# Start positions within 256 bytes for the split weight slots and the FFN activation blocks

A Trainium2 kernel in Tile, reviewed for correctness before it was run.

## The reference

~~~python
import math
import jax, jax.numpy as jnp
from jax import lax
import numpy as np
D_MODEL = 2048
BATCH = 1
SEQ = 512
DEPTH = 1
N_META = 16
ATTN_WIDTH = D_MODEL // 2
CONV_WIDTH = D_MODEL - ATTN_WIDTH
HEAD_DIM = 128
N_ATTN_HEADS = ATTN_WIDTH // HEAD_DIM
CONV_K = 3
D_FF = -(-(8 * D_MODEL) // (3 * 256)) * 256
Q_BLOCK = 128
IN_COLS = 3 * ATTN_WIDTH + 3 * CONV_WIDTH
EPS = 1e-6
kernel_name = "hymba_stickbreak_shortconv_swiglu"
def _rmsnorm(x, g):
    xf = x.astype(jnp.float32)
    y = xf * lax.rsqrt(jnp.mean(xf * xf, axis=-1, keepdims=True) + EPS)
    return (y * g.astype(jnp.float32)).astype(x.dtype)
def _stick_breaking_block(q_blk, k_ctx, v_ctx, q_start):
    nq = q_blk.shape[1]
    nk = k_ctx.shape[1]
    z = jnp.einsum('bqhd,bkhd->bhqk', q_blk.astype(jnp.float32),
                   k_ctx.astype(jnp.float32)) / math.sqrt(HEAD_DIM)
    qpos = q_start + jnp.arange(nq)
    kpos = jnp.arange(nk)
    causal = kpos[None, :] < qpos[:, None]
    log_beta = jax.nn.log_sigmoid(z)
    log_keep = jnp.where(causal, jax.nn.log_sigmoid(-z), 0.0)
    log_pass = lax.cumsum(log_keep, axis=3, reverse=True) - log_keep
    w = jnp.where(causal, jnp.exp(log_beta + log_pass), 0.0)
    o = jnp.einsum('bhqk,bkhd->bqhd', w, v_ctx.astype(jnp.float32))
    return o.astype(q_blk.dtype)
def _stick_breaking_attention(q, k, v):
    bounds = [(0, N_META)] + [(N_META + i * Q_BLOCK, N_META + (i + 1) * Q_BLOCK)
                              for i in range(SEQ // Q_BLOCK)]
    outs = [_stick_breaking_block(q[:, s:e], k[:, :e], v[:, :e], s) for s, e in bounds]
    return jnp.concatenate(outs, axis=1)
def _causal_dwconv(u, w):
    rhs = w[:, None, :].astype(u.dtype)
    return lax.conv_general_dilated(
        u, rhs, window_strides=(1,), padding=[(CONV_K - 1, 0)],
        dimension_numbers=('NWC', 'WIO', 'NWC'), feature_group_count=u.shape[-1])
def setup_inputs(seed: int = 0) -> dict:
    key = jax.random.key(seed)
    ks = jax.random.split(key, 16)
    f32 = jnp.float32
    def gain(k, shape):
        return 1.0 + 0.02 * jax.random.normal(k, shape, f32)
    return {
        "x": jax.random.normal(ks[0], (BATCH, SEQ, D_MODEL), f32),
        "meta_tokens": jax.random.normal(ks[1], (N_META, D_MODEL), f32),
        "g_mix": gain(ks[2], (DEPTH, D_MODEL)),
        "w_in": jax.random.normal(ks[3], (DEPTH, D_MODEL, IN_COLS), f32) * D_MODEL ** -0.5,
        "g_q": gain(ks[4], (DEPTH, HEAD_DIM)),
        "g_k": gain(ks[5], (DEPTH, HEAD_DIM)),
        "conv_w": jax.random.normal(ks[6], (DEPTH, CONV_K, CONV_WIDTH), f32) * CONV_K ** -0.5,
        "g_attn_out": gain(ks[7], (DEPTH, ATTN_WIDTH)),
        "g_conv_out": gain(ks[8], (DEPTH, CONV_WIDTH)),
        "w_out": jax.random.normal(ks[9], (DEPTH, D_MODEL, D_MODEL), f32) * D_MODEL ** -0.5,
        "g_ffn": gain(ks[10], (DEPTH, D_MODEL)),
        "w_gate": jax.random.normal(ks[11], (DEPTH, D_MODEL, D_FF), f32) * D_MODEL ** -0.5,
        "w_up": jax.random.normal(ks[12], (DEPTH, D_MODEL, D_FF), f32) * D_MODEL ** -0.5,
        "w_down": jax.random.normal(ks[13], (DEPTH, D_FF, D_MODEL), f32) * D_FF ** -0.5,
    }
def reference(x, meta_tokens, g_mix, w_in, g_q, g_k, conv_w, g_attn_out, g_conv_out,
              w_out, g_ffn, w_gate, w_up, w_down):
    b = x.shape[0]
    meta = jnp.broadcast_to(meta_tokens.astype(x.dtype)[None], (b, N_META, D_MODEL))
    h = jnp.concatenate([meta, x], axis=1)
    L = h.shape[1]
    for l in range(DEPTH):
        n = _rmsnorm(h, g_mix[l])
        p = n @ w_in[l]
        q, k, v, gb, gc, u = jnp.split(
            p, np.cumsum([ATTN_WIDTH, ATTN_WIDTH, ATTN_WIDTH, CONV_WIDTH, CONV_WIDTH]), axis=-1)
        q = _rmsnorm(q.reshape(b, L, N_ATTN_HEADS, HEAD_DIM), g_q[l])
        k = _rmsnorm(k.reshape(b, L, N_ATTN_HEADS, HEAD_DIM), g_k[l])
        v = v.reshape(b, L, N_ATTN_HEADS, HEAD_DIM)
        o_attn = _stick_breaking_attention(q, k, v).reshape(b, L, ATTN_WIDTH)
        o_conv = gb * _causal_dwconv(gc * u, conv_w[l])
        o = jnp.concatenate([_rmsnorm(o_attn, g_attn_out[l]),
                             _rmsnorm(o_conv, g_conv_out[l])], axis=-1)
        h = h + o @ w_out[l]
        n2 = _rmsnorm(h, g_ffn[l])
        h = h + (jax.nn.silu(n2 @ w_gate[l]) * (n2 @ w_up[l])) @ w_down[l]
    return h[:, N_META:]
_drawn_inputs = setup_inputs
def setup_inputs(seed=0):
    import zlib
    import numpy as np
    out = dict(_drawn_inputs(seed))
    spreads = {}
    factors = {'g_q': 8.0, 'g_k': 8.0, 'g_attn_out': 5.297, 'g_conv_out': 5.618, 'g_ffn': 5.113}
    for name, (base, spread) in spreads.items():
        noise = np.random.default_rng([zlib.crc32(name.encode()), seed]).standard_normal(out[name].shape)
        drawn = base * np.exp(spread * noise) if base else spread * noise
        out[name] = __import__('jax').numpy.asarray(drawn.astype(out[name].dtype))
    for name, factor in factors.items():
        out[name] = (out[name] * factor).astype(out[name].dtype)
    return out
~~~

## The kernel before

This version passed the check below.

Parts that the change does not touch are left out, as marked.

~~~python
import math
from contextlib import ExitStack
import concourse.bass as bass
import concourse.tile as tile
from concourse import mybir
from concourse.masks import make_identity
from concourse._compat import with_exitstack
F32 = mybir.dt.float32
F32R = mybir.dt.float32r
AF = mybir.ActivationFunctionType
ALU = mybir.AluOpType
PSUM = bass.MemoryType.PSUM
P = 128
D = 2048
SEQ = 512
META = 16
L = META + SEQ
HEADS = 8
FF = 5632
KT = D // P
FT = FF // P
CHUNKS = (4, 6, 6, 6)
T2 = SEQ // 2
EPS = 1e-6
Q0 = [0, 112, 240, 368, 496]
@with_exitstack
def hybrid_layer(ctx: ExitStack, tc: tile.TileContext, xT, w_in, w_out, w_gu, w_down, vecs, out):
    nc = tc.nc
    ve, sc, gp, pe = nc.vector, nc.scalar, nc.gpsimd, nc.tensor
    def open_pool(name, bufs=1, **kw):
        return tc.alloc_tile_pool(name=name, bufs=bufs, reuse_waits="tile", **kw)
    keep = ctx.enter_context(tc.tile_pool(name="keep", bufs=1))
    sw = open_pool("sw", side="right")
    npool = open_pool("npool", side="right")
    rpool = open_pool("rpool", side="right")
# ... lines 36 to 40 left out
    n_tmp = [0]
    def t512(cols=SEQ, tag="t", bufs=6):
        n_tmp[0] += 1
        pool = atmp if tag == "r" else tmp
        return pool.tile([P, cols], F32, tag=tag, bufs=bufs, name=f"tmp{n_tmp[0]}")
    def small(name):
        return sm.tile([P, 512], F32, tag="sm", name=name)
    vec = keep.tile([P, 75], F32, name="vec")
    sc.dma_start(vec, vecs)
    sc.preload_act_table_set("natural_log_exp_and_others")
    g_mix, g_ffn = vec[:, 0:16], vec[:, 16:32]
    g_att, g_cnv = vec[:, 32:40], vec[:, 40:48]
    g_q, g_k = vec[:, 48:49], vec[:, 49:50]
    cw = vec[:, 50:74]
    ones = const.tile([P, P], F32, name="ones")
    ve.memset(ones, 1.0)
    one = const.tile([P, 1], F32, name="one")
    ve.memset(one, 1.0)
    warm = small("warm")
    for i in range(10):
        pe.matmul(warm[:, :P], ones, ones, start=True, stop=True)
    ident = const.tile([P, P], F32, name="ident")
    make_identity(nc, ident)
    later = const.tile([P, P], F32, name="later")
    gp.affine_select(
        out=later, in_=ones, pattern=[[-1, P]], compare_op=ALU.is_gt, fill=0.0, base=0,
        channel_multiplier=1,
    )
    ones_r = keep.tile([P, P], F32R, name="ones_r")
    ve.tensor_copy(ones_r, ones)
    gq_s = const.tile([P, 1], F32, name="gq_s")
    ve.tensor_scalar(gq_s, g_q, 1.0 / math.sqrt(P), None, ALU.mult)
    OUT_TILES = [k + 8 * half for k in range(8) for half in (1, 0)]
    CONV_FIRST = 2
    loads, ents, pairs = [], [], []
    def plan_raw(src, n):
        ents.append(("raw", len(loads)))
        loads.append((("raw", len(loads)), n, src))
    def plan_pair(n, srcs, first=False):
        i = len(pairs)
        pairs.append((n, first))
        for q in ("21", "11", "12", "22") if first else ("11", "12", "22", "21"):
            loads.append(((i, q), n, srcs[("11", "12", "21", "22").index(q)]))
        for s in (5, 0, 1, 2, 3, 4, 6) if first else range(7):
            ents.append((i, s))
    def two_down(j, n):
        return 2 * n, [
            w_down[4 * j + m : 4 * j + m + 3 : 2, k, :, : n * P].rearrange("t p c -> p t c") for k in range(2) for m in range(2)
        ]
    def columns(c):
        return [w_in[i, k] for k in range(2) for i in c]
    FIRST = ((0, 2), (2, 4), (4, 8), (8, 12), (12, 16))
    for a, b in FIRST:
        for c in (8, 0):
            plan_raw(w_in[c, a // 8][:, (a % 8) * P : (a % 8 + b - a) * P], b - a)
    for j in range(HEADS):
        for c in (8 + j, j, 16 + j)[0 if j else 2 :]:
            for b in range(2):
                plan_raw(w_in[c, b], 8)
    for j in range(CONV_FIRST):
        for c in (32 + j, 40 + j, 24 + j):
            for b in range(2):
                plan_raw(w_in[c, b], 8)
    for j in range(CONV_FIRST, HEADS, 2):
        for c in ((32 + j, 40 + j), (33 + j, 41 + j), (24 + j, 25 + j)):
            plan_pair(8, columns(c), not pairs)
    for i, b in ((0, 1), (1, 1), (0, 0), (1, 0), *((i, b) for i in range(2, KT - 2) for b in range(2)), (14, 0), (15, 0), (14, 1), (15, 1)):
        plan_raw(w_out[OUT_TILES[i], b], 8)
    conv_pairs = len(pairs)
    for f in range(FT):
        plan_pair(8, [w_gu[n, f, k] for k in range(2) for n in range(2)], not f)
    k0 = CHUNKS[0]
    for j in range(KT // 4):
        plan_pair(*two_down(j, k0))
    for n in CHUNKS[1:]:
        for j in range(KT // 2):
            plan_pair(n, [w_down[2 * j + m, k][:, k0 * P : (k0 + n) * P] for k in range(2) for m in range(2)])
        k0 += n
    EARLY = {loads[i][0]: i for i in range(2 * len(FIRST) + 2)}
    quads, sums, split_w, used, loaded = {}, {}, [], [0], [0]
    sixth = next(n for n, (i, _) in enumerate(ents) if i != "raw" and pairs[i][0] == 6)
    w_buf = sw.tile([P, 6 * 8 * P], F32, name="w_buf")
    s_buf = sw.tile([P, 3 * 2 * 8 * P], F32R, name="s_buf")
    PLACES = (0, 1024, 2048, 3072)
    MOVED = {0: (0,), 1024: (768,), 2048: (1536, 2304), 3072: (3072, 5376)}
    SUMS = {8: (4096, 5120), 6: (3840, 4608)}
    n_sums = [1]
    HEAD_PLACES = [sum(2 * (b - a) * P for a, b in FIRST[:i]) + m * (b - a) * P for i, (a, b) in enumerate(FIRST) for m in range(2)]
    HEAD_PLACES += [4096, 5120]
    def load_at(place):
        key, n, w = loads[loaded[0]]
        loaded[0] += 1
        t = w_buf[:, place : place + n * P]
        quads[key] = t, place, n
        nc.sync.dma_start(t.rearrange("p (t c) -> p t c", t=2) if len(w.shape) == 3 else t, w)
    def done_with(key):
        _, place, n = quads[key]
        if key not in EARLY and loaded[0] < len(loads):
            for p in MOVED[place] if loads[loaded[0]][1] == 6 != n else (place,):
                load_at(p)
    def ahead(e):
        return 3 if e > sixth + 2 else 2
    def split_quad(src, n, turn=False):
        k, slots = (len(split_w) - sixth), 4 if n == 6 else 3
        w = len(range(0, 6144, slots)) // 2
        t = s_buf[:, k % slots * 2 * w :][:, : 2 * w].rearrange("p (a c) -> p a c", a=2)
        hi, lo = (t[:, i, : n * P] for i in range(2))
        sc.copy(hi, src)
        in_turn(ve.tensor_tensor(lo, src, hi.bitcast(F32), ALU.subtract), turn)
        split_w.append((hi, lo, n))
    late = []
    def in_order(inst, on):
        if on:
            tc.stamp_issue_order_token(inst.ins, "third_pair")
    def in_turn(inst, on=True):
        if on:
            tc.stamp_issue_order_token(inst.ins, "first_pairs")
    def add_quads(i, name, a, b, turn=False):
        n = pairs[i][0]
        o = SUMS[n][n_sums[0] % 2]
        n_sums[0] += 1
        sums[name] = w_buf[:, o : o + n * P]
        in_turn(ve.tensor_tensor(sums[name], a, b, ALU.add), turn)
    def prepare():
        i, s = ents[len(split_w)]
        with tc.high_priority():
            if i == "raw":
                split_quad(quads[i, s][0], loads[s][1])
                done_with((i, s))
                return
            n, first = pairs[i]
            second = i == conv_pairs + 1
            b = {q: quads[i, q][0] for q in ("11", "12", "21", "22") if (i, q) in quads}
            def add_t3():
                add_quads(i, "t3", b["12"], b["22"], second)
                done_with((i, "12"))
            def add_last():
                ve.tensor_tensor(sums["t2"], sums["t2"], b["21"], ALU.add)
                done_with((i, "21"))
            if s == 0:
                split_quad(b["11"], n, second)
                add_quads(i, "t1", b["11"], b["12"], second)
                done_with((i, "11"))
            elif s == 1:
                split_quad(sums["t1"], n, second)
                add_quads(i, "t2", sums["t1"], b["22"], second)
                if not first and not second:
                    add_t3()
            elif s == 2:
                split_quad(sums["t2"], n, second)
                if first or second:
                    add_t3()
            elif s == 3:
                split_quad(b["22"], n)
                done_with((i, "22"))
            elif s == 4:
                split_quad(sums["t3"], n)
            elif s == 5:
                split_quad(b["21"], n)
                if not first:
                    add_last()
            else:
                if first:
                    add_last()
                split_quad(sums["t2"], n, i == conv_pairs)
    limit = [len(ents)]
    def next_w():
        i = used[0]
        used[0] += 1
        while len(split_w) < limit[0] and len(split_w) <= i + ahead(len(split_w)):
            prepare()
        return split_w[i]
    waiting = []
    def after(k_tiles, work):
        waiting.append([k_tiles, work])
    def tick():
        for w in waiting:
            w[0] -= 1
        while any(w[0] <= 0 for w in waiting):
            w = next(w for w in waiting if w[0] <= 0)
            waiting.remove(w)
            w[1]()
    def product_steps(parts, acts, n):
        k, last = 0, n - 1
        while k <= last:
            hi, lo, m = next_w()
            for j in range(m):
                wh, wl = hi[:, j * P : (j + 1) * P], lo[:, j * P : (j + 1) * P]
                ah, al = acts[k]
                for ps, a, b in parts:
                    pe.matmul(ps, wh, ah[:, a:b], start=k == 0, stop=False)
# ... lines 232 to 237 left out
            yield
    def product(parts, acts):
        for _ in product_steps(parts, acts, len(acts)):
            pass
    def split(hi, lo, src, eng=ve, turn=False):
# ... lines 243 to 260 left out
    dram = ctx.enter_context(tc.tile_pool(name="dram", bufs=1, space=bass.MemoryType.DRAM))
    accpool = open_pool("accpool")
    xpool = open_pool("xpool", KT, side="right")
    H = L // 2
    n_hl, ROW = [], 2304 // 4
    accs = [pool.tile([P, L], F32, name=f"acc_x{i}") for i, pool in enumerate((rpool, atmp))]
    acc = accs[0]
    ms, r, eps_r2, r2 = accs[1], rpool.tile([P, L], F32, name="r"), accs[1], acc
# ... lines 269 to 278 left out
    def load_x(k):
        xts.append(xpool.tile([P, L], F32, tag="xt", name=f"xt{k}"))
        nc.sync.dma_start(xts[k], xT[k])
    def split_x(k):
        nh, nl = (npool.tile([P, ROW], F32R, tag=f"{t}{k}", name=f"{t}{k}")[:, :L] for t in ("nh", "nl"))
        if k == KT - 1:
            npool.tile([P, 8], F32, name="pad_n")
# ... lines 286 to 296 left out
    pk0 = pp.tile([P, 2, 512], F32, tag="pp", name="pk0")
    pq0 = pp.tile([P, 2, 512], F32, tag="pp", name="pq0")
# ... lines 299 to 301 left out
    ]
    for i, (a, b) in enumerate(FIRST):
        for m in range(2):
            if i or m:
                load_at(HEAD_PLACES[2 * i + m])
            for k in range(len(xts), (a + b) // 2 if m == 0 else b):
                load_x(k)
            if not (i or m):
                load_at(HEAD_PLACES[0])
    for place in HEAD_PLACES[2 * len(FIRST) :]:
        load_at(place)
    limit[0] = 2 * len(FIRST)
    for a, b in FIRST:
        for k in range(a, b):
            split_x(k)
        if b == KT:
            for place in PLACES:
                load_at(place)
            limit[0] = len(ents)
        for step in steps:
            next(step)
# ... lines 323 to 325 left out
    later_r = const.tile([P, P], F32R, name="later_r")
    ve.tensor_copy(later_r, later)
    carry = const.tile([P, P], F32R, name="carry")
# ... lines 329 to 332 left out
    kns = [apool.tile([P, 640], F32, name=f"kn{i}") for i in range(1)]
    for t in kns:
        gp.memset(t[:, L:640], 0.0)
    acc_c = accpool.tile([P, SEQ], F32, name="acc_c")
    acc_a = accpool.tile([P, SEQ], F32, name="acc_a")
    def o_slots(pool, name, n):
        t = pool.tile([P, 2 * n * SEQ], F32R, name=name)
# ... lines 340 to 343 left out
    fc = dram.tile([P, 4, 2, 8, CH], F32R, name="fc")
    def form_blocks(k):
        x4 = stage.tile([P, 4, CH], F32, tag="x4", name=f"x4_{k}")
        st = stage.tile([P, 8 * CH], F32R, tag="st", name=f"st4_{k}").rearrange("p (i a t) -> p i a t", i=4, a=2)
# ... lines 348 to 358 left out
    def stage_out(name):
        t = stage.tile([P, 8 * CH], F32R, tag="st", name=f"st_{name}")[:, : 2 * SEQ].rearrange("p (a t) -> p a t", a=2)
        def store():
            od[name] = dram.tile([P, 2, SEQ], F32R, name=f"od_{name}")
# ... lines 363 to 368 left out
    def qk_norm(ps, g, cols, dst, parts_of, name):
        raw = t512(L, "e", 2)[:, :cols]
        s = t512(L, "e2", 2)[:, :cols]
        sh = apool.tile([P, L], F32R, tag="sh", name=f"sh_{name}")[:, :cols]
        sl = apool.tile([P, L], F32R, tag="sl", name=f"sl_{name}")[:, :cols]
        cuts = [(0, cols)] if cols == SEQ else [(0, H), (H, L)]
        raw_v, s_v = (raw, s) if cols == SEQ else (two(raw), two(s))
        sc.activation(s_v, ps, AF.Square)
        sc.activation(raw_v, ps, AF.Copy, scale=g)
        split(sh, sl, s)
        def finish():
# ... lines 380 to 388 left out
            rsqrt(y, v, cols)
            ve.tensor_tensor(dst, raw, y, ALU.mult)
            hi, lo, n = parts_of
            split(hi, lo, dst[:, :n])
        return finish
    SEG = [(0, 512), (512, 912), (912, 1344)]
    def head(h):
        if h:
            pk = pp.tile([P, 2, 512], F32, tag="pp", name=f"pk{h}")
# ... lines 398 to 401 left out
        kh = apool.tile([P, 384], F32R, tag="kh", name=f"kh{h}")
        kl = apool.tile([P, 384], F32R, tag="kl", name=f"kl{h}")
        after(8 if h else 11, qk_norm(halves(pk, H), g_k, L, kn[:, :L], (kh, kl, 384), f"k{h}"))
        if h:
            pq = pp.tile([P, 2, 512], F32, tag="pp", name=f"pq{h}")
# ... lines 407 to 409 left out
        qn = apool.tile([P, SEQ], F32, tag="qn", name=f"qn{h}")
        qh = apool.tile([P, SEQ], F32R, tag="qh", name=f"qh{h}")
        ql = apool.tile([P, SEQ], F32R, tag="ql", name=f"ql{h}")
        after(9 if h else 12, qk_norm(pq[:, 0, :], gq_s, SEQ, qn, (qh, ql, SEQ), f"q{h}"))
        pv = pp.tile([P, 2, 512], F32, tag="pp", name=f"pv{h}")
# ... lines 415 to 418 left out
    def attend(h, kn, kh, kl, qn, qh, ql, vt):
# ... lines 420 to 423 left out
        vh = apool.tile([P, 384], F32R, tag="vh", name=f"vh{h}")
        vl = apool.tile([P, 384], F32R, tag="vl", name=f"vl{h}")
        v32 = apool.tile([P, 256], F32, tag="v32", name=f"v32{h}")
# ... lines 427 to 441 left out
        lw = apool.tile([P, 1344], F32, tag="lw", name=f"lw{h}")
        sp = apool.tile([P, 1344], F32, tag="sp", name=f"sp{h}")
        lb = apool.tile([P, 1344], F32, tag="lb", name=f"lb{h}")
# ... lines 445 to 453 left out
        for s in (2, 1, 0):
# ... lines 455 to 462 left out
            th = apool.tile([P, b - a], F32R, tag=f"th{s}", name=f"sph{h}_{s}")
            tl = apool.tile([P, b - a], F32R, tag=f"tl{s}", name=f"spl{h}_{s}")
            split(th, tl, sp[:, a:b])
            hl[s] = (th, tl)
            if s == 2:
# ... lines 468 to 472 left out
                bh = apool.tile([P, 288], F32R, tag="bh", name=f"bh{h}")
                bl = apool.tile([P, 288], F32R, tag="bl", name=f"bl{h}")
# ... lines 475 to 477 left out
        def sums(s):
# ... lines 479 to 499 left out
            th = apool.tile([P, b - a], F32R, tag=f"th{s}", name=f"wh{h}_{s}")
            tl = apool.tile([P, b - a], F32R, tag=f"tl{s}", name=f"wl{h}_{s}")
# ... lines 502 to 538 left out
    def scale_a():
        sh, sl = (tmp.tile([P, SEQ], F32R, tag=t, bufs=2, name=f"{t}_a") for t in ("e", "e2"))
# ... lines 541 to 561 left out
    for j in range(CONV_FIRST):
# ... lines 563 to 566 left out
        for c in (c1, c2):
            p = pp.tile([P, 2, 512], F32, tag="pp", name="pcu")
# ... lines 569 to 572 left out
        pb = pp.tile([P, 2, 512], F32, tag="pp", name=f"pb{j}")
# ... lines 574 to 576 left out
        if j == 0:
# ... lines 578 to 583 left out
            blk = blk_pool.tile([P, 3, 2, 8, CH], F32R, name="blk")
            for i, n in enumerate((3, 0, 2)):
                for part in range(2):
                    gp.dma_start(blk[:, i, part], fc[:, n, part], max_dma_last_dim=4160)
# ... lines 588 to 605 left out
    ocpool.tile([P, 48], F32, name="pad_oc")
    oc_mid = o_slots(ocpool, "oc", HEADS - 2 - CONV_FIRST)
    cpool = open_pool("cpool")
    sides = cpool.tile([P, 3 * CH], F32, name="sides_c")
    xyz = open_pool("xyz_c", 2, space=PSUM)
    xyz.tile([P, 512], F32, tag="pad", bufs=1, name="pad_xyz")
# ... lines 612 to 621 left out
    def pair_product(acts, c1, c2, sides, m=1, fourth=None, second=None):
        i, cols = ents[used[0]][0], c1.shape[-1]
        w, first = cols // m, pairs[i][1]
        def bank(name):
            return xyz.tile([P, 512], F32, tag=name, name=f"{name}{i}")[:, :cols]
# ... lines 627 to 632 left out
        p1, p5, u2 = side("p1"), side("p5"), side("u2")
        if first:
            block_product(y, acts[5], True, m)
        block_product(x, acts[0], True, m)
        with tc.high_priority(1 << 20):
            sc.copy(p1, x)
        block_product(z, acts[1], True, m)
        with tc.high_priority(1 << 20):
            sc.copy(p5, z)
        block_product(x, acts[2], False, m)
        with tc.high_priority(1 << 20):
            in_order(sc.copy(u2, x), i == conv_pairs + 2)
        if late:
            late.pop()()
        block_product(z, acts[3], False, m)
        with tc.high_priority(1 << 20):
            in_turn(ve.scalar_tensor_tensor(c2[:, 0], z, -1.0, u2, ALU.mult, ALU.subtract), i == conv_pairs)
        if fourth:
            fourth()
        block_product(x, acts[4], False, m)
        with tc.high_priority(1 << 20):
            in_turn(ve.scalar_tensor_tensor(c2[:, 1], x, -1.0, p5, ALU.mult, ALU.subtract), i == conv_pairs)
        if second:
            second()
        if not first:
            block_product(y, acts[5], True, m)
        ve.tensor_tensor(c1[:, 0], y, p1, ALU.add)
        block_product(x, acts[6], False, m)
        return x
    def pair(acts):
        c1, c2 = halves_of("e"), halves_of("e2")
        x = pair_product(acts, two(c1), two(c2), sides)
        sc.copy(two(c1)[:, 1], x)
        return c1, c2
    for j in range(CONV_FIRST, HEADS, 2):
        ys = []
        for m in range(2):
            c1, c2 = pair(conv_acts)
            ys.append(t512(SEQ, "v", 2)[:, :SEQ])
            conv_taps(j + m, two(c1), two(c2), ys[m])
        gbs = pair(conv_acts)
        if j < HEADS - 2:
            slots = [oc_mid[:, j + m - CONV_FIRST] for m in range(2)]
        else:
            cpool.release()
            blk_pool.release()
            oc2_pool = open_pool("oc2_pool")
            oc_end = o_slots(oc2_pool, "oc_end", 2)
            oc_01 = o_slots(oc2_pool, "oc_01", CONV_FIRST)
            slots = [oc_end[:, m] for m in range(2)]
            oapool = open_pool("oapool")
            oa_all = o_slots(oapool, "oa", HEADS)
            with tc.high_priority():
                for name, t in [(f"c{m}", oc_01[:, m]) for m in range(2)] + [(f"a{h}", oa_all[:, h]) for h in range(HEADS)]:
                    gp.dma_start(t, od[name])
        for m in range(2):
            s = t512(SEQ, "e", 2)[:, :SEQ] if j == HEADS - 2 else cpool.tile([P, SEQ], F32, tag="s", name=f"sq{j}_{m}")
            with tc.high_priority(1 << 20) if j == HEADS - 2 else ExitStack():
                conv_out(j + m, gbs[m][:, META - C0 :], ys[m], slots[m][:, 0], slots[m][:, 1], s, ve)
    oc = [oc_01[:, 0], oc_01[:, 1], *(oc_mid[:, i] for i in range(HEADS - 2 - CONV_FIRST)), oc_end[:, 0], oc_end[:, 1]]
    oc_order = (*range(CONV_FIRST, HEADS), *range(CONV_FIRST))
    xyz.release()
    pp = open_pool("pp_o", 2, space=PSUM)
    sm = open_pool("sm_o", 4, space=PSUM)
    tmp.release()
    rpool.release()
    npool.release()
    hpool = open_pool("hpool", side="right")
    acc_h = hpool.tile([P, SEQ], F32, name="acc_h")
    def wide_product(ps, slots, order=range(HEADS), parts=1):
        hi, lo, _ = next_w()
        for part in range(parts):
            for k in order[part * 4 : part * 4 + 4] if parts > 1 else order:
                kk = slice(k * P, (k + 1) * P)
                ah, al = slots[k][:, 0], slots[k][:, 1]
                pe.matmul(ps, hi[:, kk], ah, start=k == order[0], stop=False)
                pe.matmul(ps, hi[:, kk], al, start=False, stop=False)
                pe.matmul(ps, lo[:, kk], ah, start=False, stop=k == order[-1])
                tick()
            yield
    fpool = open_pool("fpool", side="right")
    hbuf = open_pool("hbuf", side="right")
    def slots(pool, dt, m, n, name, tail=60, **kw):
        c = 2 * m * n * T2
        t = pool.tile([P, 4 + c + tail], dt, name=name, **kw)
        t = t[:, 4 : 4 + c].rearrange("p (s a k t) -> p s a k t", s=m, a=2, k=n)
        return [t[:, s] for s in range(m)]
    def slot(pool, dt, n, tag, name, **kw):
        return slots(pool, dt, 1, n, name, tag=tag, **kw)[0]
    def pad(pool, n):
        pool.tile([P, n // 4], F32, name=f"pad_{pool.name}")
    acts = {}
    for i in (0, 1, 2, 5):
        acts[i] = slot(fpool, F32R, 8, f"f{i}", f"f{i}")
    pad(fpool, 160)
    fx = {i: dram.tile([P, 2, 8, T2], F32R, name=f"fx{i}") for i in (3, 4, 6)}
    def wide_tmp(tag, dt=F32, bufs=1):
        n_tmp[0] += 1
        return hbuf.tile([P, SEQ], dt, tag=tag, bufs=bufs, name=f"w{n_tmp[0]}")
    def scale_c():
        v = hbuf.tile([P, 2 * SEQ], F32, tag="st", name="scale_v")
        w = (wide_tmp("t1", F32R), wide_tmp("t2", F32R), wide_tmp("h", bufs=2), v[:, :SEQ], wide_tmp("s"))
        token_scale(acc_c, acc_c, 1024, "c", w)
    after(13, scale_c)
    oa = [oa_all[:, h] for h in range(HEADS)]
    ps_out = []
    def new_ps():
        ps_out.append(pp.tile([P, 2, 512], F32, tag="pp", name=f"po{len(ps_out)}"))
        return ps_out[-1]
    def run(steps):
        for _ in steps:
            pass
    limit[0] = used[0] + 3
    steps = [wide_product(new_ps()[:, 1, :], oc, oc_order, 2) for _ in range(2)]
    for _ in range(2):
        for step in steps:
            next(step)
    limit[0] = len(ents)
    for i in range(2):
        run(wide_product(ps_out[i][:, 0, :], oa))
    def attention_half(i, eng):
        hj, t1 = wide_tmp("h", bufs=2), wide_tmp("t1")
        gp.dma_start(hj, xT[OUT_TILES[i]][:, META:])
        ve.tensor_tensor(t1, ps_out[i][:, 0, :], acc_a, ALU.mult)
        eng.tensor_tensor(hj, hj, t1, ALU.add)
        return hj
    for i, j in enumerate(OUT_TILES):
        half, k = divmod(j, 8)
        if 0 < i < KT - 1:
            run(wide_product(new_ps()[:, 0, :], oa))
            if i < KT - 3:
                run(wide_product(ps_out[-1][:, 1, :], oc))
        if i < KT - 2:
            hj = attention_half(i, gp if half else ve)
        elif i == KT - 2:
            hs = [attention_half(m, ve) for m in (i, i + 1)]
        conv_half = ps_out[i][:, 1, :]
        if i >= KT - 2:
            hj, conv_half = hs[i - KT], small(f"po_c{i}")
            run(wide_product(conv_half, oc))
        t2 = wide_tmp("t2")
        if half == 1:
            src = hbuf.tile([P, 8, T2], F32, tag="src", name=f"src{k}")
        def residual(eng):
            ve.tensor_tensor(t2, conv_half, acc_c, ALU.mult)
            eng.tensor_tensor(hj, hj, t2, ALU.add)
            sc.activation(src[:, 2 * half : 2 * half + 2], two(hj), AF.Copy, scale=g_ffn[:, j : j + 1])
        def split_f(s, i):
            split(acts[s][:, 0, k], acts[s][:, 1, k], src[:, i])
        def mixed_blocks():
            split_f(0, 0)
            ve.tensor_tensor(src[:, 4], src[:, 3], src[:, 1], ALU.subtract)
            split_f(1, 4)
            ve.scalar_tensor_tensor(src[:, 5], src[:, 4], -1.0, src[:, 0], ALU.mult, ALU.subtract)
            split_f(2, 5)
            ve.scalar_tensor_tensor(src[:, 6], src[:, 5], -1.0, src[:, 2], ALU.mult, ALU.subtract)
            ve.tensor_tensor(src[:, 7], src[:, 0], src[:, 1], ALU.subtract)
        if i == KT - 1:
            with tc.high_priority(1 << 20):
                residual(ve)
                mixed_blocks()
                square_sum(acc_h, hj, False, wide_tmp("s"), ve)
            oapool.release()
            oc2_pool.release()
            ocpool.release()
            accpool.release()
            fp = open_pool("fp")
            sides = fp.tile([P, 3 * T2], F32, name="sides")
            rings_p = {0: open_pool("ring_0")}
            pad(rings_p[0], 32)
            rings, n_ring, ring = {}, [6], {}
            groups = {0: (0, 1), 1: (1, 2), 3: (1, 1), 4: (1, 1), 5: (1, 1), 6: (2, 1), 7: (2, 5)}
            def new_places(i):
                p, m = groups[i]
                for n, t in enumerate(slots(rings_p[p], F32R, m, 6, f"ring{i}", tail=4 if i == 7 else 60, tag=f"ring{i}")):
                    ring[i + n] = t
            def ring_place():
                n_ring[0] += 1
                return ring[(n_ring[0] - 1) % 12]
            new_places(0)
            fpool_4 = open_pool("fpool_4")
            acts[4] = slot(fpool_4, F32R, 8, "f4", "f4")
            gu_pool = open_pool("gu_pool")
            gu = [gu_pool.tile([P, 2, T2], F32, name=f"gu{m}") for m in range(2)]
            pad(gu_pool, 768)
            fpool_last = open_pool("fpool_last")
            acts[3] = slot(fpool_last, F32R, 8, "f3", "f3")
            acts[6] = slot(fpool_last, F32R, 8, "f6", "f6", tail=4)
            for s, n in ((3, 6), (6, 7)):
                for part in range(2):
                    nc.sync.dma_start(acts[s][:, part, :n].bitcast(F32), fx[s][:, part, :n].bitcast(F32), max_dma_last_dim=4096)
            for part in range(2):
                gp.dma_start(acts[4][:, part, :6], fx[4][:, part, :6], max_dma_last_dim=4096)
            for s in (3, 4):
                gp.dma_start(acts[s][:, :, 6], fx[s][:, :, 6])
            split_f(3, 6)
            split_f(4, 7)
            split_f(6, 3)
        else:
            residual(gp if half and i < KT - 2 else ve)
            if half:
                split_f(5, 2)
                if i < KT - 2:
                    st = hbuf.tile([P, 2, 2, T2], F32R, tag="st", name=f"st{j}")[:, :, 0]
                    split(st[:, 0], st[:, 1], src[:, 3])
                    gp.dma_start(fx[6][:, :, k], st)
            else:
                mixed_blocks()
                st = hbuf.tile([P, 2, 2, T2], F32R, tag="st", name=f"st{j}")
                split(st[:, 0], st[:, 1], src[:, 6:8])
                for n, s in enumerate((3, 4)):
                    gp.dma_start(fx[s][:, :, k], st[:, :, n])
        if i < KT - 1:
            square_sum(acc_h, hj, i == 0, wide_tmp("s"), gp if i < KT - 2 else ve)
        (gp if i < KT - 2 else nc.sync).dma_start(out[j], hj)
    assert not waiting
    def act_of(t):
        return lambda part, k: t[:, part, k]
    acts_of = [act_of(acts[s]) for s in range(7)]
    hbuf.release()
    sm.release()
    pp.release()
    xyz = open_pool("xyz", 2, space=PSUM)
    sm = open_pool("sm2", 1, space=PSUM)
    assert used[0] == ents.index((conv_pairs, 5))
    apool = open_pool("apool")
    h_work = []
    def h_sum():
        w = apool.tile([P, 5, SEQ], F32R, tag="s5", name="work_r")
        a, b = apool.tile([P, 2, SEQ], F32, tag="odd", name="work_a"), apool.tile([P, SEQ], F32, tag="even", name="work_b")
        h_work.extend((w[:, 0], w[:, 1], a[:, 0], a[:, 1], b))
        h_work.append(token_sum(acc_h, "h", h_work))
    r_h = two(acc_h)
    fd = [[dram.tile([P, 2, n, T2], F32R, name=f"fd{c}_{s}") for s in range(7)] for c, n in enumerate(CHUNKS)]
    at = [(c, k) for c, n in enumerate(CHUNKS) for k in range(n)]
    def store_acts(blks, n, slots, kp, turn=False):
        t = apool.tile([P, 2, n, T2], F32R, tag=f"s{n}", name=f"s{kp}_{n}")
        split(t[:, 0], t[:, 1], blks, turn=turn)
        c, k = at[kp]
        for i, s in enumerate(slots):
            if kp < FT // 2 - 1:
                gp.dma_start(fd[c][s][:, :, k], t[:, :, i])
            else:
                nc.sync.dma_start(fd[c][s][:, :, k].bitcast(F32), t[:, :, i].bitcast(F32))
    even = [None]
    def gate(f, g1, u1, x):
        sc.copy(g1[:, 1], x)
        ve.tensor_tensor(g1, g1, r_h, ALU.mult)
        sc.activation(g1, g1, AF.Silu)
        if f % 2 == 0:
            even[0] = even_f = apool.tile([P, 3, T2], F32, tag="even", name=f"even{f}")
            ve.tensor_tensor(even_f[:, 0:3:2], g1, u1, ALU.mult)
            ve.tensor_tensor(even_f[:, 1], even_f[:, 0], even_f[:, 2], ALU.subtract)
            store_acts(even_f[:, 0:2], 2, (0, 4), f // 2)
        else:
            even_f = even[0]
            odd = apool.tile([P, 5, T2], F32, tag="odd", name=f"odd{f}")
            ve.tensor_tensor(odd[:, 0:2], g1, u1, ALU.mult)
            ve.tensor_tensor(odd[:, 2], odd[:, 1], even_f[:, 2], ALU.subtract)
            ve.scalar_tensor_tensor(odd[:, 3], odd[:, 2], -1.0, even_f[:, 0], ALU.mult, ALU.subtract)
            ve.scalar_tensor_tensor(odd[:, 4], odd[:, 3], -1.0, odd[:, 0], ALU.mult, ALU.subtract)
            if f == 1:
                late.append(lambda: store_acts(odd, 5, (5, 6, 1, 2, 3), 0, True))
            else:
                store_acts(odd, 5, (5, 6, 1, 2, 3), f // 2)
    def load_acts(c, s, behind=None):
        if c < len(CHUNKS):
            n = CHUNKS[c]
            if c:
# ... lines 902 to 904 left out
            elif s:
                rings[c, s] = slot(first, F32R, n, f"first{s}", f"first{s}")
            else:
                rings[c, s] = ring[0][:, :, :n]
            for part in range(2):
                gp.dma_start(rings[c, s][:, part], fd[c][s][:, part], max_dma_last_dim=3072)
    for f in range(FT):
        g1, u1 = gu
        x = pair_product(acts_of, g1, u1, sides, 1, None, None if f else h_sum)
        if not f:
            token_scale(acc_h, acc_h, D, "h", h_work[:5], h_work[5])
        if f < FT - 1:
            gate(f, g1, u1, x)
        if f == 2 * CHUNKS[0] + 1:
            load_acts(0, 0)
    fpool.release()
    first = open_pool("ring_first", side="right")
    with tc.high_priority(1 << 20):
        for s in range(1, 7):
            load_acts(0, s)
    d2 = first.tile([P, 4, SEQ], F32, name="d2")
    pad(first, 11936 - 8192)
    gate(FT - 1, g1, u1, x)
    apool.release()
    fpool_last.release()
    gu_pool.release()
    fpool_4.release()
    cpool = open_pool("cpool")
    d = cpool.tile([P, 4, SEQ], F32, name="d")
# ... lines 934 to 949 left out
    for j in range(KT // 4):
# ... lines 951 to 965 left out
        first_sums(4 * j, c1, x, 2)
    for c in range(1, len(CHUNKS)):
        end = c == len(CHUNKS) - 1
        for j in range(KT // 2):
            if 1 <= j <= 5:
# ... lines 971 to 974 left out
            if last_pair:
                h2 = slots(rings_p[1], F32, 1, 2, "h2", tag="ring4")[0].rearrange("p a k t -> p (a k) t")
                h2 = [h2[:, 2 * m : 2 * m + 2] for m in range(2)]
                for m in (1, 0):
# ... lines 979 to 1006 left out
    sw.tile([P, 24], F32, name="pad_sw")
    sw.release()
def kernel(**inputs):
    import numpy as np
# ... lines 1011 to 1020 left out
    xT = np.concatenate([a("meta_tokens"), a("x")[0]], axis=0).T
    down = a("w_down")[0].reshape(FT // 2, 2, P, KT, P).transpose(3, 1, 2, 0, 4)
    arrays = {
        "xT": np.ascontiguousarray(xT).reshape(KT, P, L),
        "w_in": tiles(a("w_in")[0], 1024),
        "w_out": tiles(a("w_out")[0], 1024),
        "w_gu": np.stack([tiles(a("w_gate")[0], 1024), tiles(a("w_up")[0], 1024)]),
        "w_down": np.ascontiguousarray(down).reshape(KT, 2, P, FT // 2 * P),
        "vecs": np.ascontiguousarray(
            np.concatenate(
# ... lines 1031 to 1045 left out
    args = [nc.dram_tensor(n, v.shape, mybir.dt.from_np(v.dtype), kind="ExternalInput").ap() for n, v in arrays.items()]
    out = nc.dram_tensor("out_T", (KT, P, SEQ), F32, kind="ExternalOutput").ap()
# ... lines 1048 to 1053 left out
~~~

## The change

The split weights (`hi`, `lo`) and the FFN activation blocks used to start at the same position modulo 256 bytes every time. The change rotates that position. `place_in_256` gives each head, conv pair or pair of FFN products its own offset inside the weight ring `s_buf`, which grows by 64 elements to hold the largest shift. `slots` takes a `lead`, so blocks 0 to 5 each start at a different position inside the 64 spare elements they already had.

~~~diff
--- before.py
+++ after.py
@@ -119,9 +119,9 @@
     EARLY = {loads[i][0]: i for i in range(2 * len(FIRST) + 2)}
     quads, sums, split_w, used, loaded = {}, {}, [], [0], [0]
     sixth = next(n for n, (i, _) in enumerate(ents) if i != "raw" and pairs[i][0] == 6)
     w_buf = sw.tile([P, 6 * 8 * P], F32, name="w_buf")
-    s_buf = sw.tile([P, 3 * 2 * 8 * P], F32R, name="s_buf")
+    s_buf = sw.tile([P, 3 * 2 * 8 * P + 64], F32R, name="s_buf")
     PLACES = (0, 1024, 2048, 3072)
     MOVED = {0: (0,), 1024: (768,), 2048: (1536, 2304), 3072: (3072, 5376)}
     SUMS = {8: (4096, 5120), 6: (3840, 4608)}
     n_sums = [1]
@@ -139,12 +139,23 @@
             for p in MOVED[place] if loads[loaded[0]][1] == 6 != n else (place,):
                 load_at(p)
     def ahead(e):
         return 3 if e > sixth + 2 else 2
+    raws = [e for e in ents if e[0] == "raw"]
+    raw_at = {e: i for i, e in enumerate(raws)}
+    def place_in_256(e):
+        if e[0] == "raw":
+            i = raw_at[e] - 2 * len(FIRST) - 2
+            return 8 * (max(i, 0) // 6 % 8)
+        i = e[0]
+        if i < conv_pairs:
+            return 8 * (i % 8)
+        return 4 * ((i - conv_pairs) // 2 % 16) if i < conv_pairs + FT else 0
     def split_quad(src, n, turn=False):
         k, slots = (len(split_w) - sixth), 4 if n == 6 else 3
         w = len(range(0, 6144, slots)) // 2
-        t = s_buf[:, k % slots * 2 * w :][:, : 2 * w].rearrange("p (a c) -> p a c", a=2)
+        o = k % slots * 2 * w + place_in_256(ents[len(split_w)])
+        t = s_buf[:, o : o + 2 * w].rearrange("p (a c) -> p a c", a=2)
         hi, lo = (t[:, i, : n * P] for i in range(2))
         sc.copy(hi, src)
         in_turn(ve.tensor_tensor(lo, src, hi.bitcast(F32), ALU.subtract), turn)
         split_w.append((hi, lo, n))
@@ -711,20 +722,21 @@
                 tick()
             yield
     fpool = open_pool("fpool", side="right")
     hbuf = open_pool("hbuf", side="right")
-    def slots(pool, dt, m, n, name, tail=60, **kw):
+    def slots(pool, dt, m, n, name, tail=60, lead=4, **kw):
         c = 2 * m * n * T2
         t = pool.tile([P, 4 + c + tail], dt, name=name, **kw)
-        t = t[:, 4 : 4 + c].rearrange("p (s a k t) -> p s a k t", s=m, a=2, k=n)
+        t = t[:, lead : lead + c].rearrange("p (s a k t) -> p s a k t", s=m, a=2, k=n)
         return [t[:, s] for s in range(m)]
     def slot(pool, dt, n, tag, name, **kw):
         return slots(pool, dt, 1, n, name, tag=tag, **kw)[0]
     def pad(pool, n):
         pool.tile([P, n // 4], F32, name=f"pad_{pool.name}")
     acts = {}
+    LEAD = {0: 48, 1: 8, 2: 16, 3: 24, 4: 32, 5: 40}
     for i in (0, 1, 2, 5):
-        acts[i] = slot(fpool, F32R, 8, f"f{i}", f"f{i}")
+        acts[i] = slot(fpool, F32R, 8, f"f{i}", f"f{i}", lead=LEAD[i])
     pad(fpool, 160)
     fx = {i: dram.tile([P, 2, 8, T2], F32R, name=f"fx{i}") for i in (3, 4, 6)}
     def wide_tmp(tag, dt=F32, bufs=1):
         n_tmp[0] += 1
@@ -810,14 +822,14 @@
                 n_ring[0] += 1
                 return ring[(n_ring[0] - 1) % 12]
             new_places(0)
             fpool_4 = open_pool("fpool_4")
-            acts[4] = slot(fpool_4, F32R, 8, "f4", "f4")
+            acts[4] = slot(fpool_4, F32R, 8, "f4", "f4", lead=LEAD[4])
             gu_pool = open_pool("gu_pool")
             gu = [gu_pool.tile([P, 2, T2], F32, name=f"gu{m}") for m in range(2)]
             pad(gu_pool, 768)
             fpool_last = open_pool("fpool_last")
-            acts[3] = slot(fpool_last, F32R, 8, "f3", "f3")
+            acts[3] = slot(fpool_last, F32R, 8, "f3", "f3", lead=LEAD[3])
             acts[6] = slot(fpool_last, F32R, 8, "f6", "f6", tail=4)
             for s, n in ((3, 6), (6, 7)):
                 for part in range(2):
                     nc.sync.dma_start(acts[s][:, part, :n].bitcast(F32), fx[s][:, part, :n].bitcast(F32), max_dma_last_dim=4096)
~~~

## The check

The check is the build for the chip, then a run in the instruction-level simulator with its race detector on. The run must end, and the outputs must be finite and agree with the reference within bounds. The ways it can end:

A. it passes
B. a data race: two accesses to the same memory (SBUF, PSUM or DRAM) that nothing orders, a PSUM bank conflict among them
C. a semaphore race: a wait that different increments can meet, or an increment or clear that is not ordered with a wait and can change what the wait sees
D. deadlock or hang: instructions wait on each other for ever, whether the build finds the cycle, the simulator stops, or the run times out
E. NaN or inf turns up in an output or on the way
F. wrong values: finite, but they differ from the reference by more than the check allows
G. a read of memory that was never written or still holds another tile's data, or an access out of bounds
H. the build refuses the kernel: no space, an operand or instruction that the hardware rules do not allow, or a check of the builder such as low-precision accumulation
I. the chip stops the program with an error

## The review, before the run

**Split-weight ring `s_buf` (least trusted).** For n = 8 there are three slots and `w` = 1024. `hi` plus `lo` is 2048 columns, which equals the slot stride, so there is no gap between slots. The new start is `o = k % slots * 2 * w + place_in_256(...)`. The 64 extra columns sit only after the last slot. Neighbouring slots stay disjoint only while all live entries share one offset.

How many are live: `next_w` runs `prepare()` while `len(split_w) <= i + ahead(...)`, and `ahead` is 2 here. Entries i, i+1 and i+2 are therefore all written in program order before the matmuls of entry i. All three slots are live at once.

The phase follows from `sixth` = 10+2+42+12+63+32+308+28 = 497, so slot(e) = (e+1) mod 3.

The first offset change is at raw entry 18, where `(18-12)//6` = 1 gives offset 8.
- Entry 18 is in slot 1 and occupies [2056, 4104). Its `lo` is [3080, 4104).
- Entry 16 is in slot 2 with offset 0. Its `hi` is [4096, 5120).
- The last 8 columns of entry 18's `lo` overwrite the first 8 columns of entry 16's `hi`.
- `next_w` at i = 16 prepares entry 18 before it returns `split_w[16]`, so the matmuls of 16 read the overwritten columns.

Entry 16 is the first half of head 1's V weights. Eight V channels lose the high part of K-tile 0, one of 16 tiles. That is an error of about a quarter of those channels' spread. The same happens at entries 24, 30 and onward, since the step of 6 keeps the slot phase.

Decreases also collide. At entry 60 the offset falls from 56 to 0. Entry 59 (slot 0) has `lo` at [1080, 2104), and entry 60's `hi` starts at 2048. So 56 columns of a residual become full-size weights of another block.

FFN pair 32 falls from 60 to 0 at entry 385 (slot 2). It overwrites [4096, 4156), the tail of entry 384's `lo`, before 384 is multiplied.

**Ordering of those overlaps.** Every access is to one tile, `s_buf`, and the framework follows overlapping ranges. The later write is ordered after the earlier write, and the matmul after both. That is a well-ordered overwrite, so neither a race nor a stale-tile read is reported. The values are finite weights.

**Deadlock.** The extra edges all run in program order. A matmul of entry i may now wait for the split of i+2. That split needs loads and the matmuls of i-1, never those of i. No cycle was found, and the order tokens are unchanged.

**Bounds of `s_buf`.** The largest FFN offset is 60, and 4096 + 60 + 2048 = 6204 ≤ 6208. The raw and conv offsets reach 56. The six-tile entries use four slots of 1536 at offset 0, ending at 6144. Safe.

**`slots` with `lead`.** The tile has 4 + c + 60 columns. The largest lead is 48, so 48 + c ≤ 64 + c. Blocks 0 to 5 keep tail 60. Block 6 has tail 4 and keeps the default lead 4. Ring tiles keep lead 4. Readers and DMAs go through the returned views, so the shift is consistent. Safe.

**Alignment.** Offsets are multiples of 4 fp32 elements, so 16 bytes. The skill's SBUF page asks only for element-size alignment. Moving operands already started 16 bytes in. Safe.

**Space.** The `sw` pool grows by 256 bytes per partition, which keeps later pools at the same position modulo 256. Visible FFN-phase tiles come to roughly 212 KB. The exact peak depends on lines left out, so a refusal for space is possible but not indicated.

**PSUM, semaphores, w_buf.** The `w_buf` places, loads, PSUM banks and start/stop flags are untouched.

**Numerics.** The three-product hi/lo scheme aims at near-fp32 accuracy. Missing or foreign weights in many blocks of V, conv, w_out and FFN cause errors far larger than rounding.

Chances: A 6%, B 2%, C 1%, D 2%, E 1%, F 81%, G 2%, H 5%, I 0%.
Forecast: F.

## The result

The version gave wrong values.

~~~text
output 0 (1, 512, 2048): relative error 1.219e-01 (under 2e-2 is asked for); farthest at (0, 401, 383): 4.655570983886719 for 23.923551559448242
~~~

## Why

The fault is in `split_quad`. The line `o = k % slots * 2 * w + place_in_256(ents[len(split_w)])` shifts an entry inside the ring, but the stride between slots is still `2 * w`. For n = 8 there are three slots and `w` is 1024, so a full entry (`hi` plus `lo`) is 2048 columns, exactly one stride. The `+ 64` on `s_buf` adds room only behind the last slot. A shifted entry in slot 0 or 1 therefore runs into the next slot.

That is harmless while the next slot's entry is shifted at least as far. It can fail when the offset changes, because three entries are live at once. In `next_w`, `ahead` returns 2 for every entry before the six-tile ones. So `while len(split_w) < limit[0] and len(split_w) <= i + ahead(len(split_w))` splits entry i+2 before it returns `split_w[i]`.

The slot number follows from `sixth`: 10 + 2 + 42 + 12 + 63 + 32 + 308 + 28 = 497, so entry e sits in slot (e + 1) mod 3.

**A rise.** Entries 12 to 17 (head 1) have offset 0. Entry 18 has `(18 - 12) // 6` = 1, so offset 8.
- Entry 16 is in slot 2, with `hi` at [4096, 5120).
- Entry 18 is in slot 1 at [2056, 4104), with `lo` at [3080, 4104).
- Columns 4096 to 4103 of entry 16's `hi` are replaced by residuals of entry 18 before the matmuls of entry 16.

Entry 16 is the first half of head 1's V weights, so eight channels lose the high part of one K-tile.

**A fall.** Entry 59 has offset 56 in slot 0, with `lo` at [1080, 2104). Entry 60 has offset 0 in slot 1, so its `hi` starts at 2048. The last 56 columns of a residual become full-size weights of another block. FFN pair 32 does the same with 60 columns: entry 385 writes from 4096, and entry 384's `lo` ends at 4156.

These overwrites recur through the heads, the conv products, `w_out` and the FFN. Each is ordered in program order within one tile and writes finite numbers. The run ended with finite values that were wrong: relative error 1.219e-01 where under 2e-2 is asked for.

The other lines of the change have nothing to do with it as far as reading shows. `lead` is at most 48 in a tile of 4 + c + 60 columns, and readers go through the returned views. The six-tile entries and the eight-tile `w_down` pairs get offset 0.

No repair is shown. The smallest is to drop `+ place_in_256(...)`, which restores the weight addressing of the version that passed. To keep the rotation, the three-slot stride can become `2 * w + 64`, with `s_buf` at 3 * 2112 = 6336 columns. Every offset is at most 60, so each shifted entry then stays within its own stride. Four-slot entries keep their stride and offset 0. Either would cure the overlap rather than quiet the check. Both are not run, and whether the extra 512 bytes per partition fit is not shown.

The evidence does not settle which collision contributes most, nor why (0, 401, 383) is the farthest element. No run separates the `s_buf` change from the `lead` change.

## On a chip

Yes: the overlapping writes and the matmuls that follow them would run in the same order and multiply the overwritten weights, giving wrong numbers without any error. This rests on the code; no chip run is shown.

## The review in hindsight

The forecast was right. The deciding step joined two counts: a full entry fills its slot exactly (2048 columns on a 2048 stride), and `ahead` keeps three entries live in three slots. From there "`next_w` at i = 16 prepares entry 18 before it returns `split_w[16]`" gave a concrete collision with column numbers. The note that all accesses fall in one tile, and so are ordered, separated wrong values from a race.

One statement is too strong: "Neighbouring slots stay disjoint only while all live entries share one offset." It is enough that the offset does not decrease from one slot to the next higher slot. At entry 161 the offset falls from 48 to 0, yet nothing collides. Entry 161 (slot 0) takes [0, 2048), entry 159 (slot 1) starts at 2096 and entry 160 (slot 2) at 4144; entry 162 then takes [2048, 4096), clear of 160 and 161. This does not touch the forecast, since the collisions it lists are real.

## What to carry to other kernels

When a per-entry shift is added to a hand-addressed ring, compare slot stride with entry length plus the largest shift; spare room at the end of the buffer protects only the last slot. Check the entries on both sides of each change of shift, with the number of entries that are live at once, for rises and for falls. Overlaps inside one tile can be fully ordered and finite, so a race check may stay silent; here it was the comparison with the reference that reported them.
